# A change to a kernel

A Trainium2 kernel in Tile. Each change is traced through the code before it is run; then its result is given, and at the end why.

## The inputs

From the reference program:

~~~python
D_MODEL = 1024
BATCH = 1
SEQ = 1024
DEPTH = 1
ML_WIDTH = D_MODEL
ML_HEADS = 4
ML_HEAD_DIM = ML_WIDTH // ML_HEADS
ML_CHUNK = 128
CONV_WIDTH = 5
DA_WIDTH = D_MODEL
DA_HEADS = 8
DA_V_DIM = DA_WIDTH // DA_HEADS
DA_QK_DIM = DA_V_DIM // 2
Q_BLOCK = 128
ROPE_THETA = 10000.0
NORM_EPS = 1e-6
SEG_SIZES = (ML_WIDTH,) * 5 + (4 * ML_HEADS,) + (DA_WIDTH,) * 4 + (D_MODEL,) * 2
PROJ_WIDTH = sum(SEG_SIZES)
kernel_name = "hybrid_mlstm_diffattn_gated_block"
_drawn_inputs = setup_inputs
def setup_inputs(seed: int = 0) -> dict:
    key = jax.random.key(seed)
    ks = jax.random.split(key, 14)
    f32 = jnp.float32
    x = jax.random.normal(ks[0], (BATCH, SEQ, D_MODEL), f32)
    positions = (jnp.arange(SEQ, dtype=jnp.int32)[None, :]
                 + jax.random.randint(ks[1], (BATCH, 1), 0, 1024, dtype=jnp.int32))
    norm_g = 1.0 + 0.02 * jax.random.normal(ks[2], (DEPTH, D_MODEL), f32)
    w_in = jax.random.normal(ks[3], (DEPTH, D_MODEL, PROJ_WIDTH), f32) * D_MODEL ** -0.5
    zeros_h = jnp.zeros((ML_HEADS,), f32)
    f_off = jnp.linspace(3.0, 6.0, ML_HEADS, dtype=f32)
    gate_offsets = jnp.stack([zeros_h, f_off, zeros_h, f_off])
    ml_gate_b = 0.1 * jax.random.normal(ks[4], (DEPTH, 4, ML_HEADS), f32) + gate_offsets[None]
    ml_conv_w = jax.random.normal(ks[5], (DEPTH, CONV_WIDTH, 2 * ML_WIDTH), f32) * CONV_WIDTH ** -0.5
    ml_norm_g = 1.0 + 0.02 * jax.random.normal(ks[6], (DEPTH, ML_HEADS, ML_HEAD_DIM), f32)
    da_lambda = 0.1 * jax.random.normal(ks[7], (DEPTH, 4, DA_QK_DIM), f32)
    da_subln_g = 1.0 + 0.02 * jax.random.normal(ks[8], (DEPTH, DA_V_DIM), f32)
    gate_b = 0.02 * jax.random.normal(ks[9], (DEPTH, 2, D_MODEL), f32)
    w_branch_a = jax.random.normal(ks[10], (DEPTH, ML_WIDTH, D_MODEL), f32) * ML_WIDTH ** -0.5
    w_branch_b = jax.random.normal(ks[11], (DEPTH, DA_WIDTH, D_MODEL), f32) * DA_WIDTH ** -0.5
    w_out = jax.random.normal(ks[12], (DEPTH, D_MODEL, D_MODEL), f32) * D_MODEL ** -0.5
    final_g = 1.0 + 0.02 * jax.random.normal(ks[13], (D_MODEL,), f32)
    return {"x": x, "positions": positions, "norm_g": norm_g, "w_in": w_in,
            "ml_gate_b": ml_gate_b, "ml_conv_w": ml_conv_w, "ml_norm_g": ml_norm_g,
            "da_lambda": da_lambda, "da_subln_g": da_subln_g, "gate_b": gate_b,
            "w_branch_a": w_branch_a, "w_branch_b": w_branch_b, "w_out": w_out,
            "final_g": final_g}
def setup_inputs(seed=0):
    import zlib
    import numpy as np
    out = dict(_drawn_inputs(seed))
    spreads = {}
    factors = {'norm_g': 4.497, 'ml_norm_g': 8.0, 'da_subln_g': 8.0, 'gate_b': 8.0, 'final_g': 2.741}
    for name, (base, spread) in spreads.items():
        noise = np.random.default_rng([zlib.crc32(name.encode()), seed]).standard_normal(out[name].shape)
        drawn = base * np.exp(spread * noise) if base else spread * noise
        out[name] = __import__('jax').numpy.asarray(drawn.astype(out[name].dtype))
    for name, factor in factors.items():
        out[name] = (out[name] * factor).astype(out[name].dtype)
    return out
~~~

## The kernel

This version passes the check below. Parts that the changes do not touch are left out, as marked.

~~~python
import numpy as np
import concourse.bass as bass
import concourse.tile as tile
from concourse import mybir
from concourse.masks import make_identity
F32 = mybir.dt.float32
F32R = mybir.dt.float32r
I32 = mybir.dt.int32
AF = mybir.ActivationFunctionType
ALU = mybir.AluOpType
AX = mybir.AxisListType
S = 1024
D = 1024
EPS = 1e-6
NH_A, DH = 4, 256
NH_B = 8
# ... lines 17 to 20 left out
OFF = dict(aq=0, ak=1024, av=2048, ao=3072, az=4096, ag=5120, bq=5136, bk=6160, bv=7184, bz=8208, ga=9232, gb=10256)
# ... lines 22 to 29 left out
FILL = (1, 0, 0, 0, 0, 0, 0, 3)
MM = 0.214
TP = 0.109
LAG = dict(Th=2.2, Sh=3.2, PVh=3.7, Mh=8.1, Fh=5.0, qk=14.0, T=6.8, PV=3.7, M=4.5, F=0.4, TTh=1.9, TT=3.2, POh=1.6,
           PO=1.7, Wh=0.3, W=2.0, STh=2.1, ST=4.9, th=1.8, t=4.1, aq=9.0, outh=6.6, out=14.0, G=18.9)
class Unit:
    __slots__ = ("cost", "fn", "keys", "tag", "hold", "name", "after", "lane")
    def __init__(self, cost, fn, keys=(), tag=None, hold=0.0, name=None, after=(), lane=0):
        self.cost, self.fn, self.keys = cost, fn, keys
        self.tag, self.hold, self.name, self.after, self.lane = tag, hold, name, after, lane
def wide(t):
    return t.rearrange("p k e -> p (k e)").rearrange("p (k e) -> p k e", e=256)
class Weaver:
    def __init__(self):
        self.now, self.free, self.ends, self.banks, self.out, self.coming = 0.0, {}, {}, {}, [], set()
    def ready(self, u):
        t = 0.0
        for n, d in u.after:
            t = max(t, self.ends.get(n, INF if n in self.coming else 0.0) + d)
        if u.tag:
            held = sorted(self.free.get(u.tag, []))
            n = self.banks.get(u.tag, 1)
            if len(held) >= n:
                t = max(t, held[-n])
        return t
    def put(self, u):
        self.now = max(self.now, self.ready(u)) + u.cost
        if u.tag:
            self.free[u.tag] = (self.free.get(u.tag, []) + [self.now + u.hold])[-8:]
        if u.name:
            self.ends[u.name] = self.now
        self.out.append(u)
    def add(self, *units):
        for u in units:
            self.put(u)
    def weave(self, *lists):
        lanes = {}
        for i, un in enumerate(lists):
            total, c = sum(u.cost for u in un) or 1.0, 0.0
            for u in un:
                lanes.setdefault((i, u.lane), []).append((c / total, u))
                c += u.cost
        self.coming = {u.name for un in lists for u in un if u.name}
        heads = list(lanes.values())
        while heads:
            best = min(heads, key=lambda l: (max(self.ready(l[0][1]), self.now), l[0][0]))
            u = best.pop(0)[1]
            self.put(u)
            self.coming.discard(u.name)
            heads = [l for l in heads if l]
class Block:
    def __init__(self, tc, A):
        self.tc, self.nc, self.A = tc, tc.nc, A
        nc = self.nc
# ... lines 84 to 90 stand in the diff
        self.gc = {}
    def mm(self, out, pairs):
        n = len(pairs)
        for i, (l, r) in enumerate(pairs):
            self.t.matmul(out, lhsT=l, rhs=r, start=(i == 0), stop=(i == n - 1))
    def tr(self, out, in_):
        k = in_.shape[0]
        self.t.transpose(out, in_, self.ident[0:k, 0:k])
    def rsqrt(self, pool, ssq, scale, bias, name, bufs=1):
        shp = list(ssq.shape)
        t = lambda n: pool.tile(shp, F32, name=f"{name}_{n}", tag=f"rsq{n}{shp[1]}", bufs=bufs)
        val, y, w = t("v"), t("y"), t("w")
        if isinstance(bias, float):
            self.v.tensor_scalar(out=val, in0=ssq, scalar1=scale, scalar2=bias, op0=ALU.mult, op1=ALU.add)
        else:
            self.v.scalar_tensor_tensor(out=val, in0=ssq, scalar=scale, in1=bias, op0=ALU.mult, op1=ALU.add)
        self.p.tensor_tensor(out=y, in0=val, in1=self.mhalf[:, 0:shp[1]], op=ALU.pow)
        self.v.tensor_tensor(out=w, in0=y, in1=y, op=ALU.mult)
        self.v.tensor_tensor(out=w, in0=w, in1=val, op=ALU.mult)
        self.v.tensor_scalar(out=w, in0=w, scalar1=-0.5, scalar2=1.5, op0=ALU.mult, op1=ALU.add)
        self.v.tensor_tensor(out=y, in0=y, in1=w, op=ALU.mult)
        return y
    def col_src(self, key):
        kind = key[0]
        if kind == "w_in":
            return self.A["w_in"][0][:, key[1]:key[1] + 128]
        return self.A[kind][0][:, key[1]:key[1] + 128]
    def load_raw(self, key):
        if key in self.raws:
            return self.raws[key]
        raw = self.wpool.tile([128, 8, 128], F32, name="raw", tag="raw")
        if key[0] == "ag":
            src = self.A["w_in"][0][:, OFF["ag"]:OFF["ag"] + 16]
            self.q.dma_start(out=raw[:, :, 0:16], in_=src.rearrange("(k p) e -> p k e", p=128))
        elif key[0] in ("av", "bv"):
            o = OFF[key[0]] + 256 * key[1]
            src = self.A["w_in"][0][512 * key[2]:512 * key[2] + 512, o:o + 256]
            self.q.dma_start(out=wide(raw), in_=src.rearrange("(k p) e -> p k e", p=128))
        else:
# ... lines 130 to 136 stand in the diff
        if key[0] == "sw":
            return self.load_form(key)
        wH = self.wpool.tile([128, 8, 128], F32R, name="wH", tag="wH")
        wL = self.wpool.tile([128, 8, 128], F32R, name="wL", tag="wL")
        wHf = wH.bitcast(F32)
        if key[0] == "rope":
            _, h, half = key
            for i, seg in enumerate(("bq", "bk")):
                raw = self.load_raw(("w_in", OFF[seg] + h * 128))
                src = raw.rearrange("p k (j t i) -> p k j t i", j=2, t=2)[:, :, :, half, :]
                c = slice(64 * i, 64 * i + 64)
                vw = lambda x: x[:, :, c].rearrange("p k (j i) -> p k j i", j=2)
                self.a.copy(vw(wH), src)
                self.p.tensor_tensor(out=vw(wL), in0=src, in1=vw(wHf), op=ALU.subtract)
        elif key[0] == "ag":
            raw = self.load_raw(key)[:, :, 0:16]
            self.p.memset(wHf[:, :, 16:32], 0.0)
            self.a.copy(wH[:, :, 0:16], raw)
            self.p.tensor_tensor(out=wH[:, :, 32:48], in0=raw, in1=wHf[:, :, 0:16], op=ALU.subtract)
            del self.raws[key]
        else:
            raw = self.load_raw(key)
            self.a.copy(wH, raw)
            if self.opening or self.ml:
                for k in range(8):
                    self.p.tensor_tensor(out=wL[:, k], in0=raw[:, k], in1=wHf[:, k], op=ALU.subtract)
            else:
# ... lines 164 to 169 stand in the diff
        self.praws[p] = raws = []
        for seg, i in self.pairs[p]:
            pool = self.wpool if p % 2 == 0 else self.s0
            t = pool.tile([128, 8, 128], F32, name="raw", tag="raw", **({} if p % 2 == 0 else dict(bufs=2)))
            o = OFF[seg] + 128 * i
            self.q.dma_start(out=t, in_=self.A["w_in"][0][:, o:o + 128].rearrange("(k p) e -> p k e", p=128))
            raws.append(t)
    def load_form(self, key):
        _, p, f = key
        a, g = self.a, self.p
        self.pair_raws(p)
        if f == 0:
            self.pair_raws(p + 1)
        r1, r2 = self.praws[p]
        tag = "wH" if (7 * p + f) % 2 == 0 else "wL"
        t = self.wpool.tile([128, 8, 128], F32R, name=tag, tag=tag)
        H, Lo = t[:, 0:4], t[:, 4:8]
        lo, hi = slice(0, 4), slice(4, 8)
        tmp = lambda n: self.s0.tile([128, 4, 128], F32, name=n, tag=n, bufs=1)
        sub = lambda out, x, y: g.tensor_tensor(out=out, in0=x, in1=y, op=ALU.subtract)
        if f == 0:
            src = r1[:, lo]
        elif f == 1:
            self.s1f, self.s2f = tmp("s1f"), tmp("s2f")
            g.tensor_tensor(out=self.s1f, in0=r2[:, lo], in1=r2[:, hi], op=ALU.add)
            sub(self.s2f, self.s1f, r1[:, lo])
            src = self.s2f
        elif f == 2:
            src = tmp("s3f")
            sub(src, r1[:, lo], r2[:, lo])
        elif f == 3:
            src = self.s1f
        elif f == 4:
            src = r1[:, hi]
        elif f == 5:
# ... lines 205 to 211 left out
        self.wt[key] = (H, Lo)
    def pair_units(self, p, sink):
        v, a = self.v, self.a
        B = lambda half, o: (self.hH[half][:, o:o + 4], self.hL[half][:, o:o + 4])
        T = lambda i: (self.TH[i], self.TL[i])
# ... lines 217 to 275 left out
    def conv_sink(self, seg, n):
        v, a, p, box = self.v, self.a, self.p, {}
        def sink(i, j, ps, rest):
# ... lines 279 to 284 left out
            got.append(j)
# ... lines 286 to 289 left out
            y = self.big("y")[:, 0:S]
            for half in range(2):
                o = half * 512
                at = lambda x: self.cd[x][2 * n + i][:, o:o + 512]
                acc = self.bank("T")
                th = self.s0.tile([128, 512], F32, name="tz", tag="tz", bufs=2)
                a.mul(acc, raw[:, o:o + 512], w(0))
                for x in range(1, 5):
                    v.scalar_tensor_tensor(out=acc, in0=raw[:, o + x:o + x + 512], scalar=w(x), in1=acc, op0=ALU.mult, op1=ALU.add)
                a.activation(out=th, in_=acc, func=AF.Tanh, scale=0.5)
                yh, H = y[:, o:o + 512], raw[:, o:o + 512]
                v.scalar_tensor_tensor(out=yh, in0=th, scalar=1.0, in1=acc, op0=ALU.add, op1=ALU.mult)
                if seg == "ak":
                    self.q.dma_start(out=at("ak"), in_=yh)
                a.copy(H.bitcast(F32R), yh)
                self.q.dma_start(out=at(seg + "H"), in_=H)
                lo = th if seg == "ak" else yh
                p.tensor_tensor(out=lo.bitcast(F32R), in0=yh, in1=H, op=ALU.subtract)
                self.q.dma_start(out=at(seg + "L"), in_=lo)
        return sink
    def run(self, units):
        order = []
        for u in units:
            for k in u.keys:
                if k not in order:
                    order.append(k)
        last = {}
        for i, u in enumerate(units):
            for k in u.keys:
                last[k] = i
        nxt = 0
        for i, u in enumerate(units):
            if u.keys:
                need = max(order.index(k) for k in u.keys) + 1
                room = lambda k: sum(1 if x[0] == "sw" else 2 for x in self.wt) + (1 if k[0] == "sw" else 2) <= 6
                ahead = lambda k: nxt < need or nxt <= need + (4 if k[0] == "sw" else 1) and room(k)
# ... lines 326 to 332 stand in the diff
                if last[k] == i:
                    del self.wt[k]
    PIECES = 8
    def proj(self, key, half, done, H=None, name=None):
        box = {}
        step = 24 // self.PIECES
        def piece(i):
            if i == 0:
                box["ps"] = self.psA.tile([128, 512], F32, name="pj", tag="pj", bufs=2)
            ps, (wH, wL) = box["ps"], self.wt[key]
            rows = H or (lambda k: (self.hH[half][:, k, :], self.hL[half][:, k, :]))
            for n in range(i * step, (i + 1) * step):
                k, m = self.terms.get((key, half, n // 3), n // 3), n % 3
                rH, rL = rows(k)
                l, r = ((wH, rH), (wH, rL), (wL, rH))[m]
                self.t.matmul(ps, lhsT=l[:, k, :], rhs=r, start=(n == 0), stop=(n == 23))
            if i == self.PIECES - 1:
                done(ps)
        un = [Unit(MM * step, lambda i=i: piece(i), (key,)) for i in range(self.PIECES)]
        un[-1].name = name
        return un
    def v_units(self, seg, n, done, after=(), order=(0, 1, 2, 3)):
        box = {}
        def piece(s2, g):
            if g == 0:
                box["ps"] = self.psA.tile([128, 2, 256], F32, name="pj", tag="pj", bufs=2)
            ps = box["ps"]
            i, kh, k0 = g // 4, (g // 2) % 2, 2 * (g % 2)
            wH, wL = (wide(x) for x in self.wt[(seg, n, kh)])
            s = 2 * s2 + i
            c = slice((s % 4) * 128, (s % 4) * 128 + 128)
            for k in range(k0, k0 + 2):
                hH, hL = (x[s // 4][:, 4 * kh + k, c] for x in (self.hH, self.hL))
                for m, (l, r) in enumerate(((hH, wH), (hL, wH), (hH, wL))):
                    self.t.matmul(ps[:, i, :], lhsT=l, rhs=r[:, k, :], start=(kh == 0 and k == 0 and m == 0),
                                  stop=(kh == 1 and k == 3 and m == 2))
            if g == 7:
                done(s2, ps)
        return [Unit(6 * TP, lambda s2=s2, g=g: piece(s2, g), ((seg, n, (g // 2) % 2),), after=after)
                for s2 in order for g in range(8)]
# ... lines 373 to 407 left out
    def load_x(self, pool, half):
        if half == 0:
            self.xs = []
        for i in range(4 * half, 4 * half + 4):
            t = pool.tile([128, D], F32, name=f"x{i}", tag=f"x{i}")
            self.q.dma_start(out=t, in_=self.A["x"][0][i * 128:(i + 1) * 128, :])
            self.xs.append(t)
# ... lines 415 to 495 left out
    def angles(self):
# ... lines 497 to 525 left out
        for src in (cs, sn):
            rep = self.big("rep")[:, 0:S].rearrange("p (k a b) -> p k a b", k=8, a=4)
            v.tensor_copy(rep, src.unsqueeze(2).broadcast_to([128, 8, 4, 32]))
            self.reps.append(rep)
    def tables(self, i, g):
        if g == 0:
            n = ("cosT", "sinT")[i]
            setattr(self, n, self.tab.tile([128, S], F32, name=n, tag=n))
# ... lines 534 to 538 left out
    def ml_gates(self):
# ... lines 540 to 649 left out
                    self.tr(ps[:, 64 * i:64 * i + 64], src[:, i * 128:(i + 1) * 128])
                dst = cp.tile([128, 4 * NC, NB, 2], F32, name="gc_" + nm)
                for i in range(NB):
                    v.tensor_copy(dst[:, :, i, :].rearrange("p r d -> p d r"),
                                  ps[:, 64 * i:64 * i + 64].rearrange("p (d r) -> p d r", d=2)[:, :, 0:4 * NC])
                self.gc[nm] = dst
            ps = self.bank("T")
            self.tr(ps[:, 0:64], X["dcb"])
            self.dec = cp.tile([128, 2, 32], F32, name="dec128")
            v.tensor_copy(self.dec.rearrange("p d r -> p (d r)"), ps[:, 0:64])
        mm = [Unit(8 * MM, lambda h=h, i=i: products(h, i), (("ag",),)) for h in range(2) for i in range(2)]
        mm[-1].name = "gates"
        return [Unit(0.0, load)], mm, [Unit(0.2, chain, name="chain", after=(("gates", 17.0),)),
                                       Unit(0.1, weights, name="weights", after=(("chain", 5.0),)),
                                       Unit(1.0, columns, after=(("weights", 5.0),))]
    def gate_units(self, seg, i):
        key = ("w_in", OFF[seg] + 128 * i)
        idx = (0 if seg == "ga" else 8) + i
        def done(half, ps):
            t = self.wpool.tile([128, 512], F32, name="gt", tag="gt")
            self.a.activation(out=t, in_=ps, func=AF.Tanh, scale=0.5, bias=self.gbh[:, idx:idx + 1])
            (self.a if self.opening else self.q).dma_start(out=self.tg[seg][i][:, half * 512:(half + 1) * 512], in_=t)
        return sum((self.proj(key, half, lambda ps, half=half: done(half, ps)) for half in range(2)), [])
    def da_proj(self, h, st):
        A, v, a, p, q = self.A, self.v, self.a, self.p, self.q
        w1 = self.w1
        fb = lambda x: x.bitcast(F32)
        kA, kB = ("rope", h, 0), ("rope", h, 1)
        def first(half, pa):
            c = slice(half * 512, (half + 1) * 512)
            m = [w1.tile([128, 512], F32, name=f"m{i}", tag=f"m{i}", bufs=1) for i in range(2)]
            st["m"] = m
            v.tensor_tensor(out=m[0], in0=pa, in1=self.cosT[:, c], op=ALU.mult)
            v.tensor_tensor(out=m[1], in0=pa, in1=self.sinT[:, c], op=ALU.mult)
        def second(half, pb):
# ... lines 685 to 693 stand in the diff
            v.tensor_tensor(out=fb(hl[:, 3]), in0=pb, in1=self.cosT[:, c], op=ALU.mult)
            p.tensor_tensor(out=m[0], in0=m[0], in1=fb(hl[:, 2]), op=ALU.subtract)
            p.tensor_tensor(out=m[1], in0=fb(hl[:, 3]), in1=m[1], op=ALU.add)
            for i in range(2):
                a.copy(hl[:, i, :], m[i])
                p.tensor_tensor(out=hl[:, 2 + i, :], in0=m[i], in1=fb(hl[:, i, :]), op=ALU.subtract)
# ... lines 700 to 709 stand in the diff
            a.activation(out=g, in_=ps, func=AF.Tanh, scale=0.5)
            v.scalar_tensor_tensor(out=g, in0=g, scalar=1.0, in1=ps, op0=ALU.add, op1=ALU.mult)
        qk = []
        for half in range(2):
            qk += self.proj(kA, half, lambda ps, half=half: first(half, ps))
# ... lines 715 to 721 stand in the diff
        def done(s2, ps):
            for i, st in enumerate(sts):
                if s2 == 0:
                    st["v"] = tuple(w1.tile([128, 8, 128], F32R, name=f"v{x}", tag=f"v{x}", bufs=3) for x in "HL")
                vH, vL = (x[:, 2 * s2:2 * s2 + 2, :] for x in st["v"])
                src = ps[:, :, 128 * i:128 * i + 128]
                a.copy(vH, src)
                v.tensor_tensor(out=vL, in0=src, in1=vH.bitcast(F32), op=ALU.subtract)
        return self.v_units("bv", n, done, ((("PV", 2 * n - 2, 3, 1), 0.0),))
    def da_parts(self, h, st):
        v, a, p, q, w1 = self.v, self.a, self.p, self.q, self.w1
        def scores(t, j):
            if t == 0 and j == 0:
                st["Z"] = w1.tile([128, 2, 8], F32, name="Z", tag="Z", bufs=2)
                st["ms"] = w1.tile([128, 8], F32, name="ms", tag="ms", bufs=2)
                st["att"] = w1.tile([128, S], F32, name="att", tag="att", bufs=1)
            qH, qL = st["q", t // 4]
            c = slice((t % 4) * 128, (t % 4) * 128 + 128)
            Z = st["Z"]
            ps = self.bank("S", (128, S))
            for x, first in ((qH, True), (qL, False)):
                for kh in range(2):
                    o = slice(kh * 512, (kh + 1) * 512)
                    self.t.matmul(ps[:, o], lhsT=x[:, j, c], rhs=st["k"][:, j, o], start=first, stop=not first)
            nm = w1.tile([128, 1], F32, name="nm", tag="nm", bufs=3)
            v.tensor_reduce(out=nm, in_=ps, axis=AX.X, op=ALU.max, negate=True)
            e = w1.tile([128, S], F32, name=f"e{j}", tag=f"e{j}", bufs=2 if j == 0 else 1)
            a.activation(out=e, in_=ps, func=AF.Exp, bias=nm[:, 0:1], accum_out=Z[:, j, t:t + 1])
            st["e", j] = e
            if j == 1:
                e0 = st["e", 0]
                r = w1.tile([128, 1], F32, name="r", tag="r", bufs=1)
                v.reciprocal(out=r, in_=Z[:, 1, t:t + 1])
                v.tensor_scalar(out=r, in0=r, scalar1=Z[:, 0, t:t + 1], scalar2=self.nlam[:, 0:1], op0=ALU.mult, op1=ALU.mult)
                v.scalar_tensor_tensor(out=e0, in0=e, scalar=r[:, 0:1], in1=e0, op0=ALU.mult, op1=ALU.add)
                st["p", t] = e0
        def transposes(t, g):
            pt = st["p", t]
            s = slice((t % 2) * 128, (t % 2) * 128 + 128)
            if t % 2 == 0:
                st["pT", t // 2, g] = (w1.tile([128, 4, 256], F32R, name="pH", tag="pH", bufs=2),
                                       w1.tile([128, 4, 256], F32R, name="pL", tag="pL", bufs=2))
# ... lines 764 to 781 left out
        def squares(t2):
# ... lines 783 to 790 left out
            if t2 == 3:
                zz = w1.tile([128, 8], F32, name="zz", tag="zz", bufs=1)
                Z0 = st["Z"][:, 0, :]
                v.scalar_tensor_tensor(out=zz, in0=Z0, scalar=EPS, in1=Z0, op0=ALU.mult, op1=ALU.mult)
                rs = self.rsqrt(w1, st["ms"], 1.0 / 128.0, zz, "rb")
# ... lines 796 to 800 left out
        def finish():
            rs = st["rs"]
            ps = self.bank("PV")
            self.tr(ps[0:8, 0:128], rs)
            rb = w1.tile([128, 512], F32, name="rb", tag="rb", bufs=1)
            rows = rb[0:8, 0:128]
            a.copy(rows, ps[0:8, 0:128])
            st["rsd"] = dr = self.dram.tile([8, 128], F32, name="rsd", tag="rsd", bufs=2)
            q.dma_start(out=dr, in_=rows)
            st["rb"] = rb
            spread(0)
        def spread(half):
            src = st["rsd"][4 * half:4 * half + 4].rearrange("(o t) c -> o (t c)", o=1).broadcast_to([128, 512])
            q.dma_start(out=st["rb"], in_=src)
        def scale(half):
            g = st["g", half]
            v.scalar_tensor_tensor(out=g, in0=g, scalar=self.subln, in1=st["rb"], op0=ALU.mult, op1=ALU.mult)
            q.dma_start(out=self.yb[h][:, half * 512:(half + 1) * 512], in_=g)
            if half == 0:
                st["rb"] = w1.tile([128, 512], F32, name="rb", tag="rb", bufs=1)
                spread(1)
        return dict(
            S=lambda t, j: Unit(4 * MM, lambda: scores(t, j), tag="S", hold=LAG["Sh"], name=("S", h, t, j), after=((("qk", h), LAG["qk"]),)),
            T=lambda t, g: Unit(4 * TP, lambda: transposes(t, g), tag="T", hold=LAG["Th"], name=("T", h, t, g),
                                after=((("S", h, t, 1), LAG["T"]),)),
            PV=lambda t2, g: Unit(12 * TP, lambda: pv(t2, g), tag="PV" if g == 0 else None, hold=LAG["PVh"], name=("PV", h, t2, g),
                                  after=((("T", h, 2 * t2 + 1, g), LAG["PV"]),)),
            M=lambda t2: Unit(2 * TP, lambda: squares(t2), tag="PV", hold=LAG["Mh"], name=("M", h, t2),
                              after=((("PV", h, t2, 1), LAG["M"]), (("z", h if t2 == 3 else -1), 0.0))),
            G=lambda half: Unit(0.0, lambda: scale(half), name=("G", h, half)),
            F=lambda: Unit(TP, finish, tag="PV", hold=LAG["Fh"], after=((("M", h, 3), LAG["F"]),)))
    @staticmethod
    def da_cycle(cur, prev, t):
        before = cur if t > 0 else prev
        un = []
        if cur:
            un.append(cur["S"](t, 0))
# ... lines 838 to 845 stand in the diff
            un += [own["PV"](pair, 0), own["PV"](pair, 1)]
        if before:
            un.append(before["T"]((t - 1) % 8, 0))
        if cur:
            un.append(cur["S"](t, 1))
        if prev and t == 3:
            un.append(prev["F"]())
        if before:
            un.append(before["T"]((t - 1) % 8, 1))
        return un
    def ml_head(self, n, st):
        v, a, p, q, w2 = self.v, self.a, self.p, self.q, self.w2
        gc = self.gc
        row = lambda c: n * NC + c
        loc = {}
        low = lambda out, x, hi: v.tensor_tensor(out=out, in0=x, in1=hi.bitcast(F32), op=ALU.subtract)
        def load_k(c):
            x = loc["ak", c] = w2.tile([128, 2, L], F32, name="akf", tag=f"kf{c}", bufs=1)
            for i in range(2):
                q.dma_start(out=x[:, i], in_=self.cd["ak"][2 * n + i][:, c * L:(c + 1) * L])
        def load_parts(seg, c):
            st[seg, c] = tuple(w2.tile([128, 2, L], F32R, name=seg + y, tag=f"{seg}{y}{c}", bufs=1) for y in "HL")
            for x, y in zip(st[seg, c], "HL"):
                for i in range(2):
                    q.dma_start(out=x[:, i].bitcast(F32), in_=self.cd[seg + y][2 * n + i][:, c * L:(c + 1) * L])
        def load_gb(c):
            for d in range(2):
                t = loc["gb", d, c] = w2.tile([128, L], F32, name="gb", tag=f"gb{d}{c}", bufs=1)
                q.dma_start(out=t, in_=self.gg[d, row(c):row(c) + 1, :].broadcast_to([128, L]))
        def vv(c, ps):
            k = c if n % 2 == 0 else (2, 1, 0, 4)[c]
            H, Lo = st["v", c] = tuple(w2.tile([128, NB, DH + 2], F32R, name=f"v{y}", tag=f"v{y}{k}", bufs=1) for y in "HL")
            p.memset(H[:, :, DH:DH + 2].bitcast(F32), 1.0)
            p.memset(Lo[:, :, DH:DH + 2].bitcast(F32), 0.0)
            a.copy(H[:, :, 0:DH], ps)
            low(Lo[:, :, 0:DH], ps, H[:, :, 0:DH])
# ... lines 882 to 902 left out
        def state(c, d, i):
# ... lines 904 to 906 left out
            prev = loc.get(("C", d, c))
            if i == 0:
                loc["C", d, to] = prev if d == 0 and prev is not None else \
                    w2.tile([128, 2, DH + 2], F32, name=f"C{d}", tag=f"C{d}", bufs=1 if d == 0 else 3)
            C = loc["C", d, to]
# ... lines 912 to 917 left out
            if prev is None:
                v.tensor_copy(C[:, i, :], ps[:, 0:DH + 2])
            else:
                v.scalar_tensor_tensor(out=C[:, i, :], in0=prev[:, i, :], scalar=self.dec[:, d, row(c):row(c) + 1],
                                       in1=ps[:, 0:DH + 2], op0=ALU.mult, op1=ALU.add)
        def split(c):
            for d in range(2):
                if (d, c) in ((0, 0), (1, NC - 1)):
                    continue
                C = loc["C", d, c]
# ... lines 928 to 932 left out
        def scores(tt):
            c, b = tt // NB, tt % NB
            ts = slice(b * 128, b * 128 + 128)
            (qH, qL), (kH, kL) = st["aq", c], st["ak", c]
            S_ps = self.bank("SS")
            pairs = []
            for i in range(2):
                pairs += [(qH[:, i, ts], kH[:, i, :]), (qH[:, i, ts], kL[:, i, :]), (qL[:, i, ts], kH[:, i, :])]
# ... lines 941 to 943 left out
            for d in range(2):
# ... lines 945 to 952 left out
                Ws.append(W)
            loc["S", tt] = (Ws, den)
        def t_tile(tt):
# ... lines 956 to 959 left out
            st["h"].append(w2.tile([128, DH], F32, name="hm", tag="hm", bufs=12))
            ts = slice(b * 128, b * 128 + 128)
            qH, qL = st["aq", c]
            dirs = [d for d in range(2) if (c > 0 if d == 0 else c < NC - 1)]
            inter = self.bank("I", (128, 2, 512))
            for d in dirs:
                CH, CL = loc["CS", d]
                pairs = []
                for i in range(2):
                    pairs += [(qH[:, i, ts], CH[:, i, :]), (qH[:, i, ts], CL[:, i, :]), (qL[:, i, ts], CH[:, i, :])]
# ... lines 970 to 1034 left out
        do = lambda f, *x: Unit(0.0, lambda: f(*x))
        step = lambda f: lambda *x: [do(f, *x)]
        return dict(k=step(load_k), HL=lambda c: [do(load_parts, seg, c) for seg in ("ak", "aq")], gb=step(load_gb),
                    v=self.v_units("av", n, vv, order=(3, 2, 1, 0)), weigh=step(weigh),
                    state=lambda c, d: [do(state, c, d, i) for i in range(2)], split=step(split), S=step(scores),
                    I=step(t_tile), T=step(transposes), P=step(pv), scale=step(scale), g=step(load_g),
                    O=lambda half: [do(out, i, half) for i in range(2)])
    def ml_units(self, heads, gates):
        x, un = heads[0], []
# ... lines 1044 to 1054 left out
        prev = None
        for n, x in enumerate(heads):
# ... lines 1057 to 1061 left out
            for t in range(8):
                y, u = (x, t - 1) if t else (prev, 7)
# ... lines 1064 to 1074 left out
                if prev and t in (1, 2):
                    un += prev["scale"](4 * t - 4)
                if y:
                    un += y["P"](u)
                if prev and t in (2, 3):
                    un += prev["O"](t - 2)[0:1]
# ... lines 1081 to 1088 left out
                if prev and t in (1, 2):
                    un += prev["scale"](4 * t - 2)
                m = share[t][1] // 2
                fill(m)
                if prev and t in (2, 3):
                    un += prev["O"](t - 2)[1:2]
                fill(share[t][1] - m)
                if prev and t in (0, 2):
                    un += prev["g"](t // 2)
# ... lines 1098 to 1100 left out
            prev = x
        m = len(other) // 2
        un += prev["T"](7) + other[:m] + prev["g"](0) + prev["P"](7) + other[m:] + prev["scale"](0) + prev["scale"](2)
        return un, prev["O"](0) + prev["g"](1) + prev["scale"](4) + prev["scale"](6) + prev["O"](1)
# ... lines 1105 to 1112 left out
        pool, bufs = {"yb": (self.wy, 16), "mb": (self.wy, 8), "r": (self.wr, 16)}[which]
        return pool.tile([128, S], dt, name="sl_" + which, tag=which, bufs=bufs)
    def mix_units(self, seg, st):
# ... lines 1116 to 1137 left out
        un = []
        for i in range(8):
            un.append(Unit(0.0, lambda i=i: start(i)))
# ... lines 1141 to 1204 left out
        un = [Unit(0.0, begin), Unit(0.0, lambda: load(0))]
# ... lines 1206 to 1209 left out
    def build(self):
        tc = self.tc
        opened = {}
        def enter(name, attr, **k):
            def f():
                cm = tc.tile_pool(name=name, bufs=1, reuse_waits="tile", **k)
                setattr(self, "_" + attr, cm.__enter__())
                setattr(self, attr, _Late(self, "_" + attr))
                opened[name] = cm
            setattr(self, attr, _Late(self, "_" + attr))
            return Unit(0.0, f)
        def banks(name, **b):
            e = enter(name, "psB", space=bass.MemoryType.PSUM)
            return Unit(0.0, lambda: (setattr(self, "banks", b), e.fn()))
        def leave(*names):
            return Unit(0.0, lambda: [opened.pop(name).__exit__(None, None, None) for name in names])
        do = lambda f, cost=0.0: Unit(cost, f)
        pool = lambda *x, **k: tc.tile_pool(*x, **k)
        with pool(name="const", bufs=1) as self.const, \
# ... lines 1229 to 1232 left out
            def keep(*engines):
                def f():
                    if kept:
                        kept.pop().__exit__(None, None, None)
                    if engines:
                        kept.append(tc.manual_schedule(engines=set(engines)))
# ... lines 1239 to 1246 left out
            for n in range(NH_A):
                for i, seg in enumerate(("ak", "aq")):
                    self.pairs.append(((seg, 2 * n), (seg, 2 * n + 1)))
                    sinks.append(self.conv_sink(seg, n))
                    self.pairs.append((("ao", 2 * n + i), ("az", 2 * n + i)))
                    sinks.append(self.oz_sink(2 * n + i))
# ... lines 1253 to 1257 left out
            fill = lambda m: sum((self.gate_units(*gq.pop(0)) for _ in range(m)), [])
            def begin():
# ... lines 1260 to 1264 left out
                self.load_small(self.p0)
                self.load_raw(keys[0])
                self.load_x(self.p0, 1)
                self.load_raw(keys[1])
                self.load_rest(self.p0)
                self.norm_gain()
            sts = [dict() for _ in range(NH_B)]
            stm = [dict() for _ in range(NH_A)]
            st3 = {}
            w = Weaver()
            w.add(enter("h", "hpool"), enter("tab", "tab", side="right"), enter("tf", "tf", side="right"),
                  enter("p0", "p0", side="right"), banks("ps0", T=6), keep(E.PE, E.Activation, E.DVE, E.Pool), do(begin))
            k = self.PIECES
            g0, g1, g2, g3 = (fill(1) for _ in range(4))
            for i, n in enumerate((0, 4, 1, 5, 2, 6, 3, 7)):
                self.terms[g0[0].keys[0], 1, i] = n
            keys = [g[0].keys[0] for g in (g0, g1, g2, g3)]
            each = lambda f: (lambda *x: do(lambda: [f(*((y,) if isinstance(y, int) else y)) for y in x]))
            nA, nB, nC, tb, tx, ld = (each(f) for f in (self.norm_a, self.norm_b, self.norm_c, self.transpose_block,
                                                        self.transpose_x, lambda i: self.load_w(keys[i])))
            sA, sB, sL = each(self.sums_a), each(self.sums_b), each(self.sums_l)
            sp, fp = each(lambda i: self.split_h(0, i, self.xps[i])), each(lambda j: self.first_part(self.p0, j))
            w.add(nA(0), nB(0), nC(0), tb(0), nA(1), nB(1), nA(2), nC(1), tb(1), nB(2), nA(3), nC(2), tb(2), nB(3), nC(3), tb(3))
            w.add(ld(0), sp(0), fp(0), *[sp(i) for i in range(1, 8)], fp(1), nA(4), ld(1), nA(5), *g0[:k])
            w.add(nB(4), nC(4), nA(6), nB(5), nC(5), nA(7), ld(2), fp(2, 3, 4, 5, 6, 7), nB(6), nC(6), nB(7), nC(7), *g1[:k])
            w.add(*g2[:4], tx(0, 4, 1, 5), *g2[4:6], sA(0), tx(2, 6), *g2[6:k])
            w.add(*g0[k:k + 4], tx(3, 7), sB((0, 1)), *g0[k + 4:k + 7], sB((0, 0)), sA(1), sL((0, 2), (0, 3)), g0[k + 7])
            w.add(sB((1, 1), (1, 0)), sA(2), sL((1, 2), (1, 3)), ld(3), *g1[k:], sB((2, 1), (2, 0)), sA(3), sL((2, 2), (2, 3)))
            w.add(*g2[k:], sB((3, 1), (3, 0)), sL((3, 2), (3, 3)), do(lambda: (self.params(), self.lam(self.p0))), keep(E.PE))
            w.add(do(lambda: setattr(self, "opening", False)), leave("p0"), enter("s0", "s0", side="right"), *g3)
            gl, gmm, (chain, weights, columns) = self.ml_gates()
            tab = [do(lambda i=i, g=g: self.tables(i, g), 4 * TP) for i in range(2) for g in range(2)]
            more = {1: gl + gmm, 4: [chain], 5: [weights], 6: [columns], 7: [do(self.angle_loads)], 8: [do(self.angles)],
                    10: tab[0:2], 11: tab[2:4]}
            for i in range(len(self.pairs)):
                w.add(*more.get(i, []), *self.pair_units(i, sinks[i]))
# ... lines 1301 to 1308 stand in the diff
                main = sum((self.da_cycle(cur, prev, t) for t in range(8)), [])
                ahead = qk[h + 1] if h + 1 < NH_B else []
                if h + 1 == NH_B:
                    nxt = fill(FILL[h]) + z[h]
                elif h % 2 == 1:
                    nxt = ahead + self.da_v((h + 1) // 2, sts[h + 1:h + 3]) + fill(FILL[h])
                else:
                    nxt = z[h - 1] + ahead + fill(FILL[h]) + z[h] if h else ahead + fill(FILL[0])
                w.weave(main, nxt)
                prev = cur
            end = sum((self.da_cycle(None, prev, t) for t in range(6)), [])
            w.weave(end[:-3], fill(2))
            more, c = fill(1), self.PIECES // 2
            w.add(*more[:c], end[-3], *more[c:2 * c], end[-2], *more[2 * c:3 * c], end[-1], *more[3 * c:])
            w.add(leave("ps1", "w1", "tab"))
            w.add(enter("w2", "w2", side="right"), banks("ps2", T=2, SS=1, PO=1, I=1))
            ml, late = self.ml_units([self.ml_head(n, stm[n]) for n in range(NH_A)], fill(2))
            w.add(do(lambda: setattr(self, "ml", True)), *ml)
            rest = fill(len(gq))
            cut = len(rest) // 4
            w.add(*rest[:5])
            w.weave(late, rest[5:cut])
            w.add(do(lambda: setattr(self, "ml", False)), leave("ps2", "w2"), enter("wy", "wy", side="right"))
            yb = lambda x: self.slot("yb")
            loads = [do(lambda k=k: st3.__setitem__(("gb", k), self.load_y(self.yb, k, yb)), 1.0) for k in range(8)]
            w.weave(loads, rest[cut:])
            w.add(leave("h"), enter("wr", "wr"))
            passB = self.mix_units("gb", st3)
            r = lambda x: self.slot("r")
            loads = [do(lambda k=k: st3.__setitem__(("ga", k), self.load_y(self.ya, k, r)), 1.0) for k in range(4)]
            w.add(*passB[:len(passB) // 2])
            w.weave(loads, passB[len(passB) // 2:])
            w.add(*[do(lambda k=k: st3.__setitem__(("ga", k), self.load_y(self.ya, k, yb))) for k in range(4, 8)])
            passA = self.mix_units("ga", st3)
            loads = [do(lambda k=k: self.load_wo(k, st3, "yb"), 1.0) for k in range(3)]
            k = len(passA) // 2
            w.add(*passA[:k])
            w.weave(loads, passA[k:2 * k - 2 * self.PIECES])
            w.add(*[do(lambda k=k: self.load_wo(k, st3, "w")) for k in (3, 4)])
            w.add(*passA[2 * k - 2 * self.PIECES:])
            w.add(*[do(lambda k=k: self.load_wo(k, st3, "r")) for k in (5, 6, 7)])
            w.add(*self.out_units(st3))
            w.add(leave("wr"), leave("wy"), keep())
            units = w.out
            self.run(units)
class _Pool:
    def __init__(self, pool, bufs):
        self.pool, self.bufs = pool, bufs
    def tile(self, shape, dt, name=None, tag=None):
        return self.pool.tile(shape, dt, name=name, tag=tag, bufs=self.bufs[tag])
# ... lines 1359 to 1361 left out
    def tile(self, *x, **k):
        return getattr(self.owner, self.attr).tile(*x, **k)
_INS = ["x", "positions", "norm_g", "w_in", "ml_gate_b", "ml_conv_w", "ml_norm_g", "da_lambda", "da_subln_g", "gate_b",
# ... lines 1365 to 1370 left out
    def add(name, a):
        arrays[f"in_{name}_dram"] = a
        args[name] = nc.dram_tensor(f"in_{name}_dram", a.shape, mybir.dt.from_np(a.dtype), kind="ExternalInput").ap()
# ... lines 1374 to 1381 left out
~~~

## The check

Each version is built for the chip and then run in the instruction-level simulator with its race detector on. The run must end, and the outputs must be finite and agree with the reference within bounds. A version can fail by a data race, a semaphore race, a deadlock, NaN or inf, wrong values, a read of memory that it has not written, or a refusal by the build. The simulator fills memory that was never written with NaN and refuses most reads of bytes that still belong to an earlier tile. Tile gives a tile its slot at its first write; tiles of one tag take their slots in the order in which the code first writes them, while other ready work may be reordered; a deadlock over slots is found when the kernel is built.

## Change 1, to the kernel above

~~~diff
--- before.py
+++ after.py
@@ -84,7 +84,7 @@
         self.v, self.a, self.p, self.t, self.q = nc.vector, nc.scalar, nc.gpsimd, nc.tensor, nc.sync
         self.wt = {}
         self.raws = {}
-        self.ml, self.opening, self.terms = False, True, {}
+        self.ml, self.opening, self.ahead, self.terms = False, True, False, {}
         self.rs, self.tk, self.loaded = {}, {}, set()
         for n in ("w1", "w2", "wy", "wr"):
             setattr(self, n, _Late(self, "_" + n))
@@ -130,7 +130,7 @@
             self.q.dma_start(out=raw, in_=self.col_src(key).rearrange("(k p) e -> p k e", p=128))
         self.raws[key] = raw
         return raw
-    def load_w(self, key):
+    def load_w(self, key, nxt=None):
         if key in self.wt:
             return
         self.loaded.add(key)
@@ -164,6 +164,8 @@
                 self.p.tensor_tensor(out=wL, in0=raw, in1=wHf, op=ALU.subtract)
             del self.raws[key]
         self.wt[key] = (wH, wL)
+        if nxt and self.ahead:
+            self.load_raw(("w_in", OFF["bq"] + nxt[1] * 128) if nxt[0] == "rope" else nxt)
     def pair_raws(self, p):
         if p >= len(self.pairs) or p in self.praws:
             return
@@ -326,7 +328,7 @@
                 while nxt < len(order) and (order[nxt] in self.loaded or not self.opening
                                             and (order[nxt][0] != "sw" or hasattr(self, "_s0")) and ahead(order[nxt])):
                     if order[nxt] not in self.loaded:
-                        self.load_w(order[nxt])
+                        self.load_w(order[nxt], order[nxt + 1] if nxt + 1 < len(order) else None)
                     nxt += 1
             u.fn()
             for k in u.keys:
@@ -685,9 +687,8 @@
             c = slice(half * 512, (half + 1) * 512)
             if half == 0:
                 st["k"] = w1.tile([128, 2, S], F32R, name="kst", tag="kst", bufs=2)
-            qH = w1.tile([128, 2, 512], F32R, name="qH", tag="qH", bufs=3)
-            qL = w1.tile([128, 2, 512], F32R, name="qL", tag="qL", bufs=3)
-            st["q", half] = (qH, qL)
+            qq = w1.tile([128, 4, 512], F32R, name="qq", tag="qq", bufs=3)
+            st["q", half] = (qq[:, 0::2], qq[:, 1::2])
             m = st["m"]
             hl = w1.tile([128, 4, 512], F32R, name="hl", tag="hl", bufs=1)
             v.tensor_tensor(out=fb(hl[:, 2]), in0=pb, in1=self.sinT[:, c], op=ALU.mult)
@@ -700,10 +701,9 @@
             dr = self.dram.tile([4, 4, 32, 512], F32, name="stk", tag="stk", bufs=2)
             for g in range(4):
                 q.dma_start(out=dr[g].rearrange("c i s -> i c s"), in_=fb(hl[32 * g:32 * g + 32]))
+            for o in range(2):
+                q.dma_start(out=fb(qq[64 * o:64 * o + 64]), in_=dr[0:2].rearrange("j (p c) i s -> (c i) (j p) s", p=2))
             q.dma_start(out=fb(st["k"][:, :, c]), in_=dr[2:4].rearrange("j c i s -> (c i) j s"))
-            for o in range(2):
-                for x, y in ((qH, 0), (qL, 2)):
-                    q.dma_start(out=fb(x[64 * o:64 * o + 64]), in_=dr[0:2, y:y + 2].rearrange("j c i s -> (c i) j s"))
         kz = ("w_in", OFF["bz"] + 128 * h)
         def zz(half, ps):
             st["g", half] = g = w1.tile([128, 512], F32, name="zg", tag="zg", bufs=2)
@@ -715,7 +715,7 @@
             qk += self.proj(kB, half, lambda ps, half=half: second(half, ps), name=("qk", h))
         z = self.proj(kz, 0, lambda ps: zz(0, ps)) + self.proj(kz, 1, lambda ps: zz(1, ps), name=("z", h))
         for half in range(2):
-            z[(half + 1) * self.PIECES - 1].after = ((("G", h - 1, half), LAG["G"]),)
+            z[(half + 1) * self.PIECES - 1].after = ((("G", h - 1, half), LAG["G"] / (half + 1)),)
         return qk, z
     def da_v(self, n, sts):
         a, v, w1 = self.a, self.v, self.w1
@@ -838,8 +838,8 @@
         own = cur if t >= 4 else prev
         if own and t % 2 == 0:
             un.append(own["M"]((t // 2 - 2) % 4))
-        if prev and t in (4, 5):
-            un.append(prev["G"](t - 4))
+        if prev and t in (4, 6):
+            un.append(prev["G"](t // 2 - 2))
         own = cur if t >= 3 else prev
         pair = ((t - 1) // 2 - 1) % 4
         if own and t % 2 == 1:
@@ -1301,8 +1301,7 @@
             w.add(leave("ps0", "s0", "tf"), enter("w1", "w1", side="right"), banks("ps1", S=2, T=1, PV=1))
             w.banks.update(S=2)
             qk, z = zip(*[self.da_proj(h, sts[h]) for h in range(NH_B)])
-            c = len(qk[0]) // 2
-            w.add(*qk[0][:c], *z[0], *qk[0][c:], *self.da_v(0, sts[0:2]))
+            w.add(do(lambda: setattr(self, "ahead", True)), *qk[0], *z[0], *self.da_v(0, sts[0:2]))
             prev = None
             for h in range(NH_B):
                 cur = self.da_parts(h, sts[h])
~~~

### Trace

1. The diff, in order.
 - `__init__`: new flag `self.ahead = False`.
 - `load_w`: new argument `nxt`. At its end, when `self.ahead` is set, it calls `load_raw` for the next key. This touches tag "raw" and `self.raws`.
 - `run`: passes `order[nxt + 1]`, or None at the end of the list.
 - `second`: tags "qH" and "qL" (3 slots each) become one tag "qq", `[128, 4, 512]`, 3 slots, with two strided views in `st["q", half]`.
 - The loads of q from `dr`: four DMAs become two, placed ahead of the k load.
 - `z` units: the delay after G becomes `LAG["G"] / (half + 1)`.
 - `da_cycle`: G moves from t in (4, 5) to t in (4, 6), with index `t // 2 - 2`.
 - `build`: the flag is set, and `qk[0]` is no longer split around `z[0]`.

2. Flag. `self.ahead` is assigned in `__init__` before any `load_w`, and a unit sets it True when the w1 phase starts. In the opening, `load_w(keys[i])` leaves `nxt` as None. The name always exists.

3. Prefetch keys. Does `load_raw` accept everything `nxt` can be? A "rope" key is turned into `("w_in", OFF["bq"] + nxt[1] * 128)`, the same key the rope branch builds for "bq". A bz or gate key is `("w_in", ...)`; "bv" and "av" keys have their own branch; other keys reach `col_src`. The "sw" and "ag" keys belong to units before the flag is set. Later, `load_raw` finds the key in `self.raws` and returns the prefetched tile, so the reader sees the DMA's bytes.

4. Prefetch slots. Could a prefetched raw hold a slot that an earlier reader needs? The order has kA directly before kB for each head, since `main` units carry no keys and `qk` is one contiguous list.
 - After kA is loaded, `nxt` is kB; its bq raw is already in `self.raws`, so nothing is allocated.
 - After kB is loaded, both rope raws have had their last read emitted, and the bz or next raw is allocated: one live.
 - At a following rope, prefetched bq plus new bk makes two live.

 The old rope load also held two live (bq, bk across halves). The live maximum stays 2, so no new slot cycle follows from the printed lines. The slot count of "raw" and the body of `load_wo` are left out.

5. qq size. Old: 2 tags x 3 x (2 x 512 x 4) = 24,576 bytes per partition. New: 3 x (4 x 512 x 4) = 24,576. Space is unchanged.

6. qq indexing. `dr` is `[4, 4, 32, 512]`: group g, column c of `hl` (0, 1 high; 2, 3 low), i, s. `"j (p c) i s -> (c i) (j p) s", p=2` gives column index 2p + c, so p = 0 is high and p = 1 low. The partition is 32c + i, 64 of them. The free index is 2j + p. Strides: j is 65,536 elements and p 32,768, so (j p) merges evenly; c is 16,384 and i 512, so (c i) merges too. The destination `qq[64*o:64*o+64]` is [64, 4, 512], the same shape. `qq[:, 0::2]` takes indices 0 and 2, high for j = 0, 1; `qq[:, 1::2]` takes 1 and 3, low. The old mapping, `dr[0:2, 0:2]` to `qH` and `dr[0:2, 2:4]` to `qL`, had the same contents. Both o = 0 and o = 1 are written, so all 128 partitions are covered.

7. Matmul operand. `x[:, j, c]` with x a view of qq is 128 partitions by 128 contiguous fp32 elements; the stride of 2 lies only in the j dimension, which is indexed away. Dim 0 still steps one row, which the Trainium skill's SBUF page requires. The operand is legal.

8. Order on the sync queue. The k load now follows the q loads. The skill's DMA page says two DMAs on one queue are not ordered by issue, so the dependence must come from semaphores. Both loads read `dr` and write tiles, which Tile tracks by access, so the semaphores are generated for the new access patterns. qq still has two tiles per head in 3 slots: head h+1's half 1 waits for head h's half 0, read by `scores` t = 0..3, just as qH did. kst has 2 slots, and its previous owner is two heads back.

9. Opening order. `qk[0]` runs kA, kB for half 0 then half 1, then `z[0]` with kz. "m" has one slot; `first` for half 1 follows `second` for half 0 in both versions. `z[0]` waits on ("G", -1, half), which is never coming, so the wait is 0. This ordering shortens the life of kA and kB.

10. G in the steady cycles. In cycle h, `prev` is head h-1. F is at t = 3, which runs `spread(0)`; G(0) comes at t = 4, where `4 // 2 - 2` = 0, and allocates the second "rb" and runs `spread(1)`; G(1) comes at t = 6, where `6 // 2 - 2` = 1. In even cycles, `z[h]` waits for ("G", h-1, 0) and ("G", h-1, 1); both are in `main` of the same weave, so `coming` holds `z` back until each is put. Cycle 7 contains G for head 6 by the same rule. Heads 0 to 6 get both halves because `range(8)` reaches 6.

11. G for the last head. Which call emits G for head 7? After the loop `prev` is head 7, and the drain is `end = sum((self.da_cycle(None, prev, t) for t in range(6)), [])`. This line is not in the diff, so t runs 0, 1, 2, 3, 4, 5.
 - t = 3: `prev["F"]()` is emitted.
 - t = 4: `t in (4, 6)` holds, G(0) is emitted.
 - t = 5: the condition fails, and no other branch applies with `cur` None (`own` is None, `before` is None).
 - t = 6: never called.

 G(1) of head 7 is therefore never built. In the old text t = 5 gave it. The old tail `end[-3]`, `end[-2]`, `end[-1]` was F, G(0), G(1); now the last two are F and G(0), and `end[-3]` is an earlier unit. The indices stay valid, so the build raises nothing there.

12. Consequence. `scale(1)` is the printed writer of `self.yb[7][:, 512:1024]`: `q.dma_start(out=self.yb[h][:, half * 512:(half + 1) * 512], in_=g)`. For head 7 that DMA is missing, so 128 x 512 elements of DRAM are never written. Later `self.load_y(self.yb, k, yb)` runs for k in 0..7, into slots of `[128, S]`. The body of `load_y` is left out, but head 7's columns 512 to 1023 are needed by branch b for sequence positions 512 and up. Nothing printed fills them otherwise.

13. Weighing. The q repacking, the prefetch and the reordered opening hold on the printed lines. The missing G(1) is certain on every schedule, because it is fixed when the unit list is made. The forecast is that the load of `yb[7]` reads DRAM that nothing wrote; NaN on the way would be the symptom if the read itself is let through. Neither a race nor a deadlock comes earlier.

Verdict before the run: it reads memory that it has not written, or goes out of bounds (chance of passing: 3 in 100).

### Result

The version produced NaN or inf.

~~~text
NonfiniteError: yb7_97 has 65536 nan elements, 50%
~~~

## Trying a fix

Steps 11 and 12 found this fault. The drain stops at `t` = 5, so `G(1)` of head 7 is missing. `yb7_97` holds 128 x 1024 elements, and the 65536 NaN, 50%, match its unwritten columns 512 to 1023. The drain must reach `t` = 6, keeping the steady cycles' new G placement.

~~~diff
--- before.py
+++ after.py
@@ -1316,5 +1316,5 @@
                 w.weave(main, nxt)
                 prev = cur
-            end = sum((self.da_cycle(None, prev, t) for t in range(6)), [])
+            end = sum((self.da_cycle(None, prev, t) for t in range(7)), [])
             w.weave(end[:-3], fill(2))
             more, c = fill(1), self.PIECES // 2
~~~

With `cur` None, `t` = 5 adds nothing and `t` = 6 adds only `G(1)`. The tail `end[-3]`, `end[-2]`, `end[-1]` is F, `G(0)`, `G(1)` again, all before `w1` is left, and both halves of `yb[7]` are written. No tile or slot is added. The remaining risk is a fault of the prefetch or of the `qq` loads that the NaN hid; the left-out slot counts leave a little doubt, but passing is likely. Chance of passing: 93 in 100.

The patched version passed the check.

The pass confirms the missing `G(1)` and bears out that the prefetch and the `qq` loads hid no fault that the check finds; the patched version was not run on a chip. The patch cures the fault: the drain now builds the missing store instead of hiding its absence. It gives up no part of the change, and the printed code shows no other drain call to mend.

## Why change 1 failed

The rule that decides the case is that a unit exists only if some caller's range reaches the trip that emits it; no semaphore or wait can supply a store that was never put in the list. It comes from the code's loop bounds; the check's NaN fill only makes the missing store visible. Before the change, `(4, 5)` lay inside the drain's `range(6)`.

A chip would be harmed too: without G(1) nothing printed puts head 7's scaled second half there, and branch b loads whatever the DRAM held (not run).

The trace in hindsight. The cause forecast was right, and steps 11 and 12 decided it. The trace ranked the read of unwritten DRAM first and NaN as its symptom; the message reports the NaN.

Step 9's "so the wait is 0" holds in effect, but its reason is incomplete. `ready` returns 0.0 + d for a missing name, so half 0 gets 18.9 and half 1 gets 18.9 / 2 = 9.45, absolute model times. The model clock is past both by then: the 64 units of `g0` to `g3`, added earlier, alone cost 64 × 3 × 0.214 = 41.1.

Steps 4 and 12 rested on left-out lines, the count of "raw" slots and the bodies of `load_wo` and `load_y`. The patched version, which keeps the prefetch, the `qq` repacking and the new opening order, passed, so in the simulator those doubts close.

To carry over. When a change moves work to a later trip of a schedule function, check every caller's range, the final drain call included, for the new trip number, and count the writes each output half then gets.
